# A change to a kernel

A Trainium2 kernel in raw Bass. Each change is traced through the code before it is run; then its result is given, and at the end why.

## The inputs

From the reference program:

~~~python
D_MODEL = 1024
BATCH = 1
SEQ = 512
DEPTH = 2
GRID_W = 64
CTX_LEN = 256
N_EVEN = (DEPTH + 1) // 2
N_ODD = DEPTH // 2
MLA_HEADS = 8
MLA_Q_RANK = 384
MLA_KV_RANK = 256
MLA_NOPE = 64
MLA_ROPE = 32
MLA_V = 64
MLA_QK = MLA_NOPE + MLA_ROPE
GQA_HEADS = 8
GQA_KV_HEADS = 2
GQA_DIM = 64
EVEN_SPLITS = (MLA_Q_RANK, MLA_KV_RANK, MLA_ROPE, GQA_HEADS * GQA_DIM,
               GQA_KV_HEADS * GQA_DIM, GQA_KV_HEADS * GQA_DIM)
EVEN_IN = sum(EVEN_SPLITS)
EVEN_MIX = MLA_HEADS * MLA_V + GQA_HEADS * GQA_DIM
MLSTM_HEADS = 8
MLSTM_QK = 64
MLSTM_V = 128
MLSTM_CONV = 3
MLSTM_CHUNK = 64
ODD_SPLITS = (2 * MLSTM_HEADS * MLSTM_QK, MLSTM_HEADS * MLSTM_V, MLSTM_HEADS * MLSTM_V, 4 * MLSTM_HEADS)
ODD_IN = sum(ODD_SPLITS)
D_FF = 2816
FFN_CONV = 3
Q_BLOCK = 128
ROPE_THETA = 10000.0
EPS = 1e-6
CHUNK = 64
N_A_LAYERS = DEPTH // 2
N_B_LAYERS = DEPTH - N_A_LAYERS
D_RNN = D_MODEL
N_LRU_BLOCKS = 8
LRU_BLOCK = D_RNN // N_LRU_BLOCKS
CONV_WIDTH = 4
LRU_C = 8.0
N_HEADS = 8
def setup_inputs(seed=0):
    out = dict(first_inputs(seed))
    for name, value in second_inputs(seed + 1).items():
        if name != "x":
            out[name + "_2"] = value
    return out
def setup_inputs(seed=0):
    import zlib
    import numpy as np
    out = dict(_drawn_inputs(seed))
    spreads = {}
    factors = {'norm1_g': 3.262,
     'ffn_conv_b': 7.068,
     'mla_qa_g': 8.0,
     'mla_kva_g': 7.062,
     'mla_q_g': 8.0,
     'mla_k_g': 8.0,
     'gqa_q_g': 8.0,
     'gqa_k_g': 8.0,
     'ml_conv_b': 7.579,
     'ml_out_g': 2.991,
     'ffn1_norm_2': 4.966,
     'ffn2_norm_2': 5.804,
     'mix_norm_2': 3.497,
     'rec_b_a_2': 8.0,
     'rec_b_x_2': 8.0,
     'kv_norm_2': 4.44,
     'k_norm_2': 8.0,
     'q_norm_2': 8.0,
     'lambda_q1_2': 6.787,
     'lambda_q2_2': 12.041,
     'sub_norm_2': 131.707}
    for name, (base, spread) in spreads.items():
        noise = np.random.default_rng([zlib.crc32(name.encode()), seed]).standard_normal(out[name].shape)
        drawn = base * np.exp(spread * noise) if base else spread * noise
        out[name] = __import__('jax').numpy.asarray(drawn.astype(out[name].dtype))
    for name, factor in factors.items():
        out[name] = (out[name] * factor).astype(out[name].dtype)
    return out
~~~

## The kernel

This version passes the check below. Parts that the changes do not touch are left out, as marked.

~~~python
from contextlib import ExitStack
import numpy as np
import concourse.bass as bass
from concourse import mybir
F32 = mybir.dt.float32
F32R = mybir.dt.float32r
ALU = mybir.AluOpType
ACT = mybir.ActivationFunctionType
AX = mybir.AxisListType
P = 128
D = 1024
KT = 8
NL = 512
NC = 256
NT = NC + NL
FT = 22
EPS = 1e-6
# ... lines 18 to 24 left out
    at, n = {}, 0
# ... lines 26 to 35 left out
        at[name] = (n, k)
# ... lines 37 to 55 left out
    at, n = {}, 0
    for name, k in CONSTS:
        at[name] = (n, k)
# ... lines 59 to 66 left out
        at = 0
# ... lines 68 to 89 left out
class Signal:
    def __init__(self, sem):
        self.sem, self.base = sem, 0
    def at(self, n):
        return (self.sem, self.base + n) if n > 0 else None
    def past(self, n):
        self.base += n
class Program:
    def __init__(self, engine):
        self.engine, self.seen = engine, {}
    def wait_ge(self, token):
        if token is not None and self.seen.get(id(token[0]), 0) < token[1]:
            self.seen[id(token[0])] = token[1]
# ... lines 103 to 113 stand in the diff
        return before
class Pair:
    def __init__(self, hi, lo):
        self.hi, self.lo = hi, lo
    def k(self, i):
        return self.hi[:, i, :], self.lo[:, i, :]
class Kernel:
    def __init__(self, nc, scope, weights, consts):
        self.nc, self.scope, self.weights, self.consts = nc, scope, weights, consts
        self.T, self.A, self.V, self.G, self.S = nc.tensor, nc.scalar, nc.vector, nc.gpsimd, nc.sync
# ... lines 124 to 137 left out
        self.ident, self.ones, self.bones = (self.CONST[:, 128 * i:128 * i + 128] for i in range(3))
        self.ps = scope.enter_context(nc.psum_tensor("ps", [P, 8, 512], F32))
        self.banks = Banks(self.ps, 7)
        self.x_ready = [None] * KT
        self.xc_ready = [None] * KT
        self.arena = []
        self.fetched = 0
    def alloc(self, scope, *shape, dt=F32):
        self.names += 1
        return scope.enter_context(self.nc.sbuf_tensor(f"t{self.names}", [P, *shape], dt))
    def alloc_pair(self, scope, *shape):
        return Pair(self.alloc(scope, *shape, dt=F32R), self.alloc(scope, *shape, dt=F32R))
    def event(self, name):
        if name not in self.events:
            self.events[name] = self.spare.pop(0) if self.spare else \
                Signal(self.scope.enter_context(self.nc.semaphore("s_" + name)))
        return self.events[name]
# ... lines 155 to 157 left out
    def vec(self, name, i=0):
        o = VEC_AT[name][0] + i
        return self.VEC[:, o:o + 1]
# ... lines 161 to 163 left out
    def eps(self, value):
        return self.SM[:, 0:1] if value == EPS else self.SM[:, 1:2]
# ... lines 166 to 172 left out
class Stream:
    def __init__(self, k, ring, pairs):
        self.k, self.ring, self.pairs, self.plan = k, ring, pairs, split_plan()
        self.raw = k.alloc(k.scope, ring, SLOT)
# ... lines 177 to 181 left out
        self.used = {}
# ... lines 183 to 201 left out
    def split_hi(self, upto):
        k = self.k
        while self.hi_next <= min(upto, len(self.plan) - 1):
            n = self.hi_next
            self.hi_next += 1
            s, o, f = n % self.ring, n % self.pairs, self.size(n)
            k.act.wait_ge(self.landed[s].at(16 * (n // self.ring + 1)))
            k.act.wait_ge(self.used[n - self.pairs] if n >= self.pairs else None)
            k.A.activation(self.hi[:, o, 0:f], self.raw[:, s, 0:f], ACT.Copy).then_inc(self.hi_done.sem, 1)
    def split_lo(self, upto):
        k = self.k
        while self.lo_next <= min(upto, len(self.plan) - 1):
            n = self.lo_next
            self.lo_next += 1
            s, o, f = n % self.ring, n % self.pairs, self.size(n)
            k.dve.wait_ge(self.hi_done.at(n + 1))
            k.V.tensor_tensor(self.lo[:, o, 0:f], self.raw[:, s, 0:f], self.hi[:, o, 0:f].bitcast(F32),
                              ALU.subtract).then_inc(self.lo_done.sem, 1)
    def operand(self, n, name, i, k=8):
        assert self.plan[n] == (name, i), (n, name, i, self.plan[n])
        self.order.append(("weight", n))
        self.k.pe.wait_ge(self.lo_done.at(n + 1))
        f, o = self.size(n), n % self.pairs
        return Pair(self.hi[:, o, 0:f].rearrange("p (k n) -> p k n", k=k),
                    self.lo[:, o, 0:f].rearrange("p (k n) -> p k n", k=k))
class Ada:
    def __init__(self, k, stream):
        self.k, self.stream = k, stream
        self.chunk, self.rows, self.cols, self.added = (k.event("ada_" + n) for n in ("chunk", "rows", "cols", "added"))
        self.count = 0
        self.when = {}
        self.bank = {}
        self.count_events()
# ... lines 235 to 242 left out
    def ready(self, layer, part):
        return self.added.at(self.when[12 * layer + 2 * part + 1])
# ... lines 245 to 271 left out
        b, before = k.banks.take(self.added.at(self.when[g - 1] + 1 if g else 1))
        self.bank[g] = b
# ... lines 274 to 313 left out
def dense(k, out, w, h, kts, ready=None):
    for i, kt in enumerate(kts):
        if ready is not None:
            k.pe.wait_ge(ready(kt))
        wh, wl = w.k(i)
        hh, hl = h(kt)
        k.T.matmul(out, wh, hh, start=(i == 0), stop=False)
        k.T.matmul(out, wh, hl, start=False, stop=False)
        ins = k.T.matmul(out, wl, hh, start=False, stop=(i == len(kts) - 1))
    return ins
class Segment:
    def __init__(self, x, ready, n, at, pair, gain, shift=None):
        self.x, self.ready, self.n, self.at, self.pair, self.gain, self.shift = x, ready, n, at, pair, gain, shift
class Norm:
    def __init__(self, k, segs, gains=(), arena=True):
        self.k, self.segs, self.gains = k, segs, gains
        self.sq, self.sm, self.sd, self.rs, self.xn, self.hh, self.hl = (
            k.event("norm_" + n) for n in ("square", "sum", "root", "rstd", "scaled", "hi", "lo"))
        self.arena = list(k.arena)
        self.back = segs[::-1]
        self.bank = []
    def ready(self, si):
        return lambda kt: self.hl.at(8 * si + kt + 1)
# ... lines 337 to 377 left out
        at = [(s, 8 * si + kt, kt) for si, s in enumerate(self.segs) for kt in range(KT)]
# ... lines 379 to 395 left out
    def end(self):
        n = 8 * len(self.segs)
        for s in (self.sq, self.sm, self.xn, self.hh, self.hl):
            s.past(n)
        for s in (self.sd, self.rs):
            s.past(len(self.segs))
class Heads:
    def __init__(self, k, tiles, rows, ones, count, turn=None, turn_rows=None, cos=None, sin=None, loaded=()):
        self.k, self.tiles, self.rows, self.ones, self.count = k, tiles, rows, ones, count
        self.turn, self.turn_rows, self.cos, self.sin, self.loaded = turn, turn_rows, cos, sin, loaded
        self.sq, self.ss, self.sd, self.rc, self.sc, self.rt, self.part, self.fin = (
            k.event("head_" + n) for n in ("square", "sum", "root", "rstd", "scaled", "turned", "part", "out"))
        self.r = {}
        for t, tile in enumerate(tiles):
            if tile["rope"]:
                self.r[t] = len(self.r)
        self.sum_bank, self.turn_bank = {}, {}
# ... lines 413 to 421 left out
        m = self.tiles[t]["mid"]
# ... lines 423 to 427 left out
        b, before = k.banks.take(self.sd.at(t + 1))
# ... lines 429 to 437 left out
        b, before = k.banks.take(self.part.at(2 * self.r[t] + 1))
        self.turn_bank[t] = b
# ... lines 440 to 444 left out
    def act_square(self, t):
        k, tile = self.k, self.tiles[t]
        for x in tile["ready"]:
            k.act.wait_ge(x)
        k.act.wait_ge(self.done(t - 2))
        k.A.activation(self.a(t)[self.rows, :], tile["src"]()[self.rows, :], ACT.Square).then_inc(self.sq.sem, 1)
    def act_root(self, t):
        if not 0 <= t < len(self.tiles):
            return
        k, n = self.k, self.tiles[t]["n"]
        k.act.wait_ge(self.ss.at(t + 1))
        k.A.activation(self.b(t)[self.rows, :], self.sum_bank[t][self.rows, 0:n], ACT.Sqrt,
                       bias=k.eps(EPS)[self.rows, :], scale=1.0 / self.count).then_inc(self.sd.sem, 1)
# ... lines 458 to 466 left out
        for rows, out in outs:
            ins = k.V.scalar_tensor_tensor(out=out, in0=tile["src"]()[rows, :], scalar=tile["gain"][rows, :],
                                           in1=b[rows, :], op0=ALU.mult, op1=ALU.mult)
# ... lines 470 to 482 left out
        for rows, out in self.tiles[t]["out"]:
            ins = k.V.tensor_tensor(out, q[rows, :], u[rows, :], ALU.add)
        ins.then_inc(self.fin.sem, 1)
    def end(self):
        n = len(self.tiles)
        for s in (self.sq, self.ss, self.sd, self.rc, self.sc):
            s.past(n)
        self.rt.past(len(self.r))
        self.part.past(2 * len(self.r))
        self.fin.past(len(self.r))
# ... lines 493 to 501 left out
        silu, eps = k.event("c_silu"), k.event("eps")
# ... lines 503 to 527 left out
        k.arena = [ada.chunk.at(16)]
def ffn(k, up, down, pairs, norm, conv, scale, scale_ready=None, ada=None, first_slot=0):
    st, segs = k.stream, norm.segs
# ... lines 531 to 533 left out
    steps, at, c = [], 0, st.n
# ... lines 535 to 538 left out
        at = min(k1 + 1, FT)
# ... lines 540 to 659 left out
    k.arena = [dd.at(24 * ns)]
    st.n = c
# ... lines 662 to 679 left out
        norm = Norm(k, segs, [k.ada.ready(layer, 4)])
        ffn(k, up, down, pairs[1::2], norm, layer, lambda m, si: k.mod(layer, 5, m, si), k.ada.ready(layer, 5), ada)
def half_ffn(k, up, down, gain, first=0):
    with ExitStack() as scope:
        pairs = [k.alloc_pair(scope, KT, NL), k.alloc_pair(scope, HID, NL)]
        norm = Norm(k, [Segment(k.X, k.x_ready, NL, 0, pairs[0], lambda kt: k.vec(gain, first + kt))])
        ffn(k, up, down, pairs[1:], norm, None, lambda m, si: 0.5)
class ProjectOut:
    def __init__(self, k, name, mixes, ready, scale, scale_ready):
        self.k, self.name, self.mixes, self.ready, self.scale, self.scale_ready = k, name, mixes, ready, scale, scale_ready
        self.done, self.res = k.event("out_done"), k.event("out_residual")
        self.c, self.ns, self.bank = k.stream.n, len(mixes), {}
    def pe(self):
        k, st = self.k, self.k.stream
# ... lines 694 to 702 left out
    def act(self):
        for m in range(8):
            self.k.stream.split_hi(self.c + m + 2)
# ... lines 706 to 718 left out
    def end(self):
        k = self.k
        k.arena = [self.done.at(8 * self.ns)]
        k.stream.n += 8
        self.done.past(8 * self.ns)
        self.res.past(8 * self.ns)
class TokenRows:
    def __init__(self, k, name, blocks, out, parts=1):
        self.k, self.name, self.blocks, self.out, self.parts = k, name, blocks, out, parts
        self.step, self.done, self.kept = k.event("rows_step"), k.event("rows_done"), k.event("rows_kept")
        self.c, self.nb, self.bank = k.stream.n, len(blocks), {}
    def pe(self, ready=None, between=None):
        k, st, nb = self.k, self.k.stream, self.nb
# ... lines 732 to 771 left out
    def dve(self, between=None):
        for q in range(8):
            self.k.stream.split_lo(self.c + q + 2)
            if between:
                between(q)
    def ready(self):
        return self.kept.at(2 * self.nb)
    def end(self):
        self.k.stream.n += 8
        self.step.past(6)
        self.done.past(2 * self.nb)
        self.kept.past(2 * self.nb)
class Units:
    def __init__(self, k, units, probs, turned, causal=False, ready=(), values_ready=(), free=(),
                 result=None, after=None):
        self.k, self.units, self.probs, self.turned, self.causal = k, units, probs, turned, causal
        self.ready, self.values_ready, self.free, self.result, self.after = ready, values_ready, free, result, after
        (self.sc, self.mx, self.neg, self.zero, self.ex, self.tn, self.ea, self.ed, self.rc, self.pv, self.fin) = (
            k.event("unit_" + n) for n in ("scores", "max", "shift", "zero", "exp", "turned", "kept_a", "kept_b",
                                            "recip", "values", "result"))
# ... lines 792 to 794 left out
        self.before = {}
# ... lines 796 to 801 left out
    def pe_program(self):
        k, units = self.k, self.units
        n = len(units)
        before = [k.banks.swap(b, None) for b in range(8)]
# ... lines 806 to 816 left out
    def pe_scores(self, i):
        k, u = self.k, self.units[i]
        s, nk = 2 * (i % 2), u["nk"]
# ... lines 820 to 827 left out
    def pe_turn(self, i):
# ... lines 829 to 838 left out
    def pe_values(self, i):
# ... lines 840 to 844 left out
        k.pe.wait_ge(self.fin.at(i - 1))
# ... lines 846 to 852 left out
    def act_program(self):
# ... lines 854 to 856 left out
        for i in range(n + 3):
# ... lines 858 to 861 left out
            if self.after and 0 <= i - 3 < n:
                self.after(i - 3)
    def act_keep(self, i):
        k, nk = self.k, min(self.units[i]["nk"], 384)
        k.act.wait_ge(self.tn.at(i + 1))
        k.act.wait_ge(self.pv.at(i - len(self.turned) + 1))
        k.A.activation(self.o(i)[:, 0:nk], k.ps[:, 4, 0:nk], ACT.Copy).then_inc(self.ea.sem, 1)
    def act_exp(self, i):
        k, nk, m, p = self.k, self.units[i]["nk"], self.small(i), self.p(i)
        s, u_scale = 2 * (i % 2), self.units[i]["scale"]
# ... lines 872 to 880 stand in the diff
                           accum_out=m[:, 2:3]).then_inc(self.ex.sem, 1)
        else:
            k.A.activation(p[:, 0:nk].rearrange("p (a n) -> p a n", a=2), k.ps[:, s:s + 2, 0:nk // 2], ACT.Exp,
                           bias=m[:, 1:2], scale=u_scale, accum_out=m[:, 2:3]).then_inc(self.ex.sem, 1)
    def pool_program(self):
        k = self.k
        for t in self.free:
            k.pool.wait_ge(t)
        for i, u in enumerate(self.units):
            k.pool.wait_ge(self.tn.at(i - len(self.probs) + 1))
            k.G.memset(self.p(i)[0:64, u["nk"] - 64:u["nk"]], 0.0).then_inc(self.zero.sem, 1)
    def dve_program(self):
# ... lines 893 to 895 left out
        for i in range(n + 3):
# ... lines 897 to 900 left out
            if 0 <= i - 3 < n:
                k.dve.wait_ge(self.pv.at(i - 3 + 1))
                k.dve.wait_ge(self.rc.at(i - 3 + 1))
                self.result(i - 3, k.ps[:, 6 + (i - 3) % 2, :], self.small(i - 3)).then_inc(self.fin.sem, 1)
    def dve_keep(self, i):
        k, nk, m = self.k, self.units[i]["nk"], self.small(i)
        if nk > 384:
            k.dve.wait_ge(self.tn.at(i + 1))
            k.dve.wait_ge(self.pv.at(i - len(self.turned) + 1))
            k.V.tensor_copy(self.o(i)[:, 384:nk], k.ps[:, 5, 0:nk - 384]).then_inc(self.ed.sem, 1)
        k.dve.wait_ge(self.ex.at(i + 1))
        k.V.reciprocal(m[:, 3:4], m[:, 2:3]).then_inc(self.rc.sem, 1)
    def dve_max(self, i):
        k, nk, m = self.k, self.units[i]["nk"], self.small(i)
        s = 2 * (i % 2)
        k.dve.wait_ge(self.sc.at(i + 1))
        if self.causal:
            k.V.tensor_reduce(m[0:64, 0:1], k.ps[0:64, s, 0:nk - 64], AX.X, ALU.max)
            k.V.tensor_reduce(m[64:128, 0:1], k.ps[64:128, s, 0:nk], AX.X, ALU.max).then_inc(self.mx.sem, 1)
        elif nk <= 512:
            k.V.tensor_reduce(m[:, 0:1], k.ps[:, s, 0:nk], AX.X, ALU.max).then_inc(self.mx.sem, 1)
# ... lines 922 to 928 stand in the diff
        last = [(0, self.ex), (2, self.ex), (4, self.ea), (6, self.fin), (7, self.fin)]
        for b, s in last:
            k.banks.free[b] = s.at(n)
        k.banks.free[1] = k.banks.free[3] = self.ex.at(n)
        k.banks.free[5] = self.ed.at(self.wide[-1])
        for s in (self.sc, self.mx, self.neg, self.ex, self.tn, self.ea, self.rc, self.pv, self.fin):
# ... lines 935 to 938 left out
def even_mixer(k):
    st, ada = k.stream, k.ada
    spans = ((NC, NL), (0, NC))
    with ExitStack() as base:
# ... lines 943 to 946 left out
        VG = k.alloc(base, 6, 128)
# ... lines 948 to 962 left out
        with ExitStack() as scope:
            H = k.alloc_pair(scope, KT, NL)
# ... lines 965 to 973 left out
            tiles = []
            for i in range(6, 11):
                for si, (off, n) in enumerate(spans):
# ... lines 977 to 982 left out
                    tiles.append(dict(src=lambda i=i, si=si, n=n: bank[(i, si)][:, 0:n], ready=[pj.at(2 * i + si + 1)],
                                      n=n, mid=None, out=out, rope=si == 0,
                                      gain=k.vec("gqa_q_g" if i < 10 else "gqa_k_g")))
# ... lines 986 to 1075 left out
        cbank, at = [], []
# ... lines 1077 to 1079 left out
        normed = {(a, latent[j][3]): e + 1 for e, (j, a, _, _) in enumerate(at)}
# ... lines 1081 to 1123 left out
        with ExitStack() as scope:
# ... lines 1125 to 1133 left out
            for kind in range(2):
                for h in range(8):
                    for si, (off, n) in enumerate(spans):
                        t = len(tiles)
                        dst = K[0:96, h, off:off + n] if kind == 0 else (QL, QC)[si][0:96, h, :]
                        tiles.append(dict(
                            src=(lambda dst=dst: dst) if kind == 0 else (lambda t=t, n=n: bank[t][0:96, 0:n]),
                            ready=[mk.at(t + 1), kc.at(t + 1)] if kind == 0 else [mp.at(t + 1)], n=n, mid=dst,
                            out=[(slice(64, 96), dst[64:96, :])] if si == 0 else [(slice(0, 96), dst)], rope=si == 0,
                            gain=k.vec("mla_k_g" if kind == 0 else "mla_q_g")))
# ... lines 1144 to 1182 left out
            def act_program():
# ... lines 1184 to 1196 left out
                for tb in range(6):
                    heads.act_root(31 + tb)
                    k.act.wait_ge(vd.at(tb + 1))
                    k.A.activation(V[:, tb, :], bank[("v", tb)], ACT.Copy).then_inc(vk.sem, 1)
            def pool_program():
                for t in t_kr + t_heads:
                    k.pool.wait_ge(t)
                k.pool.wait_ge(h_free)
                for t in range(16):
                    off, n = spans[t % 2]
                    k.G.tensor_copy(K[64:96, t // 2, off:off + n], KR[64:96, off:off + n]).then_inc(kc.sem, 1)
# ... lines 1208 to 1219 left out
            pool_program()
            dve_program()
            t_mla = [heads.fin.at(16), heads.sc.at(32)]
            c_free, t_vm = vd.at(6), vk.at(6)
            heads.end()
            for s, n in ((mp, 32), (mk, 16), (kc, 16), (vd, 6), (vk, 6)):
                s.past(n)
            units = []
            for h in range(8):
                for si, nk in ((0, NT), (1, NC)):
# ... lines 1230 to 1236 stand in the diff
                for si, nk in ((0, NT), (1, NC)):
# ... lines 1238 to 1244 stand in the diff
                           ready=t_mla + t_heads + [ada.rows.at(12)], values_ready=[t_vm, t_v], free=[c_free],
                           result=lambda i, b, m: k.V.tensor_scalar(units[i]["dst"], b[:, 0:64], m[:, 3:4], None, ALU.mult))
            attend.pe_program()
            attend.act_program()
            attend.dve_program()
            t_mix = attend.fin.at(len(units))
            attend.end()
        with ExitStack() as scope:
            M = k.alloc_pair(scope, KT, NL)
# ... lines 1254 to 1269 left out
            def act_program():
                for i, (blocks, mix, kt) in enumerate(jobs):
                    n = 128 * len(blocks)
                    k.act.wait_ge(tn.at(i + 1))
                    k.A.activation(mix.hi[:, kt, :], bank[i][:, 0:n], ACT.Copy).then_inc(hh.sem, 1)
# ... lines 1275 to 1288 left out
class RowScale:
    def __init__(self, k, HT, count, eps, summed):
        self.k, self.HT, self.count, self.eps, self.summed = k, HT, count, eps, summed
        self.root, self.rstd, self.by_act, self.by_dve = (k.event("rows_" + n) for n in ("root", "rstd", "act", "dve"))
    def tile(self, q, h):
        return self.HT[:, q, h * 128:(h + 1) * 128], self.k.SM[:, 32 + 8 * q + h:33 + 8 * q + h]
    def act(self):
        k, c = self.k, self.k.SM[:, 32:64]
        k.act.wait_ge(self.summed)
        k.A.activation(c, c, ACT.Sqrt, bias=k.eps(self.eps), scale=1.0 / self.count).then_inc(self.root.sem, 1)
        k.act.wait_ge(self.rstd.at(1))
        for q in range(4):
            for h in range(0, 8, 2):
                v, r = self.tile(q, h)
                k.A.activation(v, v, ACT.Copy, scale=r).then_inc(self.by_act.sem, 1)
    def dve(self):
        k, c = self.k, self.k.SM[:, 32:64]
        k.dve.wait_ge(self.root.at(1))
        k.V.reciprocal(c, c).then_inc(self.rstd.sem, 1)
        k.dve.wait_ge(self.rstd.at(1))
        for q in range(4):
            for h in range(1, 8, 2):
                v, r = self.tile(q, h)
                k.V.tensor_scalar(v, v, r, None, ALU.mult).then_inc(self.by_dve.sem, 1)
    def done(self):
        return [self.by_act.at(16), self.by_dve.at(16)]
    def end(self):
        self.root.past(1)
        self.rstd.past(1)
        self.by_act.past(16)
        self.by_dve.past(16)
def odd_mixer(k):
    st, ada = k.stream, k.ada
    spans = ((NC, NL), (0, NC))
    wo, bo = VEC_AT["ml_conv_w"][0], VEC_AT["ml_conv_b"][0]
    with ExitStack() as base:
        KK = k.alloc(base, 4, NT)
        QQ = k.alloc(base, 4, NL)
        V = k.alloc(base, 6, 8 * 129)
        O = k.alloc(base, 8, NL)
        G = k.alloc(base, NT)
        F = k.alloc(base, NT)
        M = k.alloc(base, NL)
# ... lines 1332 to 1537 left out
            def pool_program():
                for t in k.arena:
                    k.pool.wait_ge(t)
                k.G.memset(VH[:, :, 128:129], 1.0).then_inc(v1.sem, 1)
# ... lines 1542 to 1555 left out
        with ExitStack() as scope:
            HT = k.alloc(scope, 4, 1024)
# ... lines 1558 to 1651 left out
                def act_square(n):
                    if n < 0:
                        return
                    h, q = 2 * (n // 8) + n % 8 // 4, n % 4
                    k.act.wait_ge(fin.at(n + 1))
                    k.act.wait_ge(sq.at(n))
                    k.A.activation(SQ[:, :], HT[:, q, h * 128:(h + 1) * 128], ACT.Square,
                                   accum_out=k.SM[:, 32 + 8 * q + h:33 + 8 * q + h]).then_inc(sq.sem, 1)
# ... lines 1660 to 1799 left out
def recurrent(k):
    st = k.stream
    wo, bo, lo = (VEC_AT[n][0] for n in ("rec_conv_w_2", "rec_conv_b_2", "rec_lambda_2"))
    with ExitStack() as base:
# ... lines 1804 to 1870 left out
            def pool_program():
                for m in range(8):
                    k.pool.wait_ge(gs.at(2 * m + 2))
                    k.G.tensor_tensor(BX[:, m, :], BX[:, m, :], REC[:, m, :], ALU.mult).then_inc(xb.sem, 1)
# ... lines 1875 to 1943 left out
        with ExitStack() as scope:
# ... lines 1945 to 1947 left out
            def act_program():
                k.act.wait_ge(h_free)
                for m in range(8):
                    k.act.wait_ge(md.at(m + 1))
                    k.A.activation(MX.hi[:, m, :], GATE[:, m, :], ACT.Copy).then_inc(hh.sem, 1)
# ... lines 1953 to 1963 left out
                                          ALU.subtract).then_inc(hl.sem, 1)
                out.dve()
            out.pe()
            act_program()
            dve_program()
# ... lines 1969 to 2014 stand in the diff
    table, turn = k.alloc(scope, 1024), k.alloc(scope, 128)
    return table, turn[:, :], [k.fetch(table[:, :], k.const("rope_2")), k.fetch(turn[:, :], k.const("rot_2"))]
def shared_kv(k, KS, VS):
# ... lines 2018 to 2051 stand in the diff
        lam_bank = []
        neg_lam, q_gain, o_gain = LM[:, 4:5], LM[:, 5:6], LM[:, 6:7]
        def lambda_pe():
            b, before = k.banks.take(le.at(1))
            lam_bank.append(b)
            k.pe.wait_ge(lp.at(1))
            k.pe.wait_ge(before)
            k.T.matmul(b[:, 0:2], k.ones[0:64, :], LM[0:64, 0:2], start=True, stop=True).then_inc(ld.sem, 1)
        def lambda_act():
            k.act.wait_ge(ld.at(1))
            k.A.activation(LM[:, 2:4], lam_bank[0][:, 0:2], ACT.Exp).then_inc(le.sem, 1)
        def lambda_dve():
            k.V.tensor_tensor(LM[0:64, 0:2], k.VEC[0:64, cols[0]:cols[0] + 2], k.VEC[0:64, cols[2]:cols[2] + 2], ALU.mult)\
                .then_inc(lp.sem, 1)
            k.dve.wait_ge(le.at(1))
            k.V.tensor_tensor(LM[:, 4:5], LM[:, 3:4], LM[:, 2:3], ALU.subtract).then_inc(lv.sem, 1)
            k.dve.wait_ge(lv.at(1))
            k.V.tensor_scalar(LM[:, 4:5], LM[:, 4:5], -LAMBDA_INIT, None, ALU.add).then_inc(lv.sem, 1)
            k.V.tensor_scalar(LM[:, 5:6], k.vec("q_norm_2"), 0.125, None, ALU.mult).then_inc(lv.sem, 1)
            k.V.tensor_scalar(LM[:, 6:7], k.vec("sub_norm_2"), 1.0 - LAMBDA_INIT, None, ALU.mult).then_inc(lv.sem, 1)
            k.dve.wait_ge(lv.at(4))
        with ExitStack() as scope:
# ... lines 2074 to 2105 stand in the diff
            probs = [k.alloc(scope, NL) for _ in range(3)]
            turned = [k.alloc(scope, NT) for _ in range(3)]
            units = []
            for h in range(8):
# ... lines 2110 to 2116 stand in the diff
            def result(i, b, m):
                dst = units[i]["dst"]
                if i % 2 == 0:
                    return k.V.tensor_scalar(dst, b[:, 0:128], m[:, 3:4], None, ALU.mult)
                k.V.tensor_scalar(m[:, 4:5], m[:, 3:4], neg_lam, None, ALU.mult).then_inc(lamr.sem, 1)
                k.dve.wait_ge(lamr.at(i // 2 + 1))
                k.dve.wait_ge(attend.fin.at(i))
                return k.V.scalar_tensor_tensor(out=dst, in0=b[:, 0:128], scalar=m[:, 4:5], in1=dst, op0=ALU.mult,
                                                op1=ALU.add)
            def square(i):
                if i % 2:
                    h, q = i // 8, i // 2 % 4
                    k.act.wait_ge(attend.fin.at(i + 1))
# ... lines 2130 to 2136 stand in the diff
            attend.dve_program()
            t_sq = sq.at(32)
            inner_free = [attend.fin.at(64)]
            attend.end()
            sq.past(32)
            lamr.past(32)
        scaled = RowScale(k, HT, 128.0, SUB_EPS, t_sq)
        MX = k.alloc_pair(base, KT, NL)
        tn, hh, hl = (k.event("mix_" + n) for n in ("turned", "hi", "lo"))
        out = ProjectOut(k, "wo", [MX], lambda si, kt: hl.at(kt + 1), lambda m, si: 1.0, None)
        banks = []
# ... lines 2148 to 2158 left out
        def act_program():
            k.act.wait_ge(t_lam)
# ... lines 2161 to 2185 left out
    st, ada = k.stream, k.ada
# ... lines 2187 to 2204 left out
        k.stream = Stream(k, RING, RING)
# ... lines 2206 to 2217 left out
        k.banks.turns = 8
# ... lines 2219 to 2376 left out
~~~

## The check

Each version is built for the chip and then run in the instruction-level simulator with its race detector on. The run must end, and the outputs must be finite and agree with the reference within bounds. A version can fail by a data race, a semaphore race, a deadlock, NaN or inf, wrong values, a read of memory that it has not written, or a refusal by the build. The simulator fills memory that was never written with NaN and refuses most reads of bytes that still belong to an earlier tile.

## Change 1, to the kernel above

~~~diff
--- before.py
+++ after.py
@@ -103,11 +103,18 @@
             self.engine.wait_ge(token[0], token[1])
 class Banks:
     def __init__(self, ps, turns):
-        self.ps, self.turns, self.turn, self.free = ps, turns, 0, [None] * 8
+        self.ps, self.turns, self.turn, self.free, self.held = ps, turns, 0, [None] * 8, None
     def take(self, until):
+        if self.turn == self.held:
+            self.turn = (self.turn + 1) % self.turns
         b = self.turn
         self.turn = (b + 1) % self.turns
         return self.ps[:, b, :], self.swap(b, until)
+    def hold(self, until):
+        b = self.turn
+        bank = self.take(until)
+        self.held = b
+        return bank
     def swap(self, b, until):
         before = self.free[b]
         self.free[b] = until
@@ -872,9 +879,9 @@
         k.act.wait_ge(self.tn.at(i - len(self.probs) + 1))
         k.act.wait_ge(self.neg.at(i + 1))
         if self.causal:
-            k.A.activation(p[0:64, 0:nk - 64], k.ps[0:64, s, 0:nk - 64], ACT.Exp, bias=m[0:64, 1:2], scale=u_scale,
+            k.A.activation(p[0:64, 0:nk - 64], k.ps[0:64, s, 0:nk - 64], ACT.Exp, bias=m[0:64, 1:2], scale=u_scale[0:64, :],
                            accum_out=m[0:64, 2:3])
-            k.A.activation(p[64:128, 0:nk], k.ps[64:128, s, 0:nk], ACT.Exp, bias=m[64:128, 1:2], scale=u_scale,
+            k.A.activation(p[64:128, 0:nk], k.ps[64:128, s, 0:nk], ACT.Exp, bias=m[64:128, 1:2], scale=u_scale[64:128, :],
                            accum_out=m[64:128, 2:3]).then_inc(self.ex.sem, 1)
         elif nk <= 512:
             k.A.activation(p[:, 0:nk], k.ps[:, s, 0:nk], ACT.Exp, bias=m[:, 1:2], scale=u_scale,
@@ -922,7 +929,7 @@
         else:
             k.V.tensor_reduce(m[:, 0:1], k.ps[:, s:s + 2, 0:nk // 2], AX.XY, ALU.max).then_inc(self.mx.sem, 1)
         k.dve.wait_ge(self.mx.at(i + 1))
-        k.V.tensor_scalar(m[:, 1:2], m[:, 0:1], -self.units[i]["scale"], None, ALU.mult).then_inc(self.neg.sem, 1)
+        k.V.tensor_scalar(m[:, 1:2], m[:, 0:1], self.units[i]["shift"], None, ALU.mult).then_inc(self.neg.sem, 1)
     def end(self):
         n = len(self.units)
         k = self.k
@@ -1230,7 +1237,7 @@
                     for qb in range((4, 2)[si]):
                         tb = qb + (2 if si == 0 else 0)
                         units.append(dict(q=(QL, QC)[si][0:96, h, qb * 128:(qb + 1) * 128], k=K[0:96, h, 0:nk], nk=nk,
-                                          v=lambda c, h=h: V[:, c, 64 * h:64 * h + 64], scale=96.0 ** -0.5,
+                                          v=lambda c, h=h: V[:, c, 64 * h:64 * h + 64], scale=96.0 ** -0.5, shift=-96.0 ** -0.5,
                                           dst=MT[:, tb, 64 * h:64 * h + 64]))
             for h in range(8):
                 rows, g = slice(64 * (h % 2), 64 * (h % 2) + 64), h // 4
@@ -1238,7 +1245,7 @@
                     for qb in range((4, 2)[si]):
                         tb = qb + (2 if si == 0 else 0)
                         units.append(dict(q=GR[rows, h // 2, tb * 128:(tb + 1) * 128], k=KG[rows, g, 0:nk], nk=nk,
-                                          v=lambda c, g=g: VG[:, c, 64 * g:64 * g + 64], scale=0.125,
+                                          v=lambda c, g=g: VG[:, c, 64 * g:64 * g + 64], scale=0.125, shift=-0.125,
                                           dst=MT[:, tb, 512 + 64 * h:576 + 64 * h]))
             attend = Units(k, units, [CP[:, 768 * i:768 * i + 768] for i in range(2)],
                            [CP[:, 1536 + 768 * i:2304 + 768 * i] for i in range(3)],
@@ -1969,46 +1976,55 @@
             out.end()
             for s in (md, hh, hl):
                 s.past(8)
-class HeadProjection:
-    def __init__(self, k, name, norm, h, gain, out, table, turn, loaded):
-        self.k, self.name, self.norm, self.h = k, name, norm, h
-        self.done, self.c, self.bank = k.event("qk_done"), k.stream.n, {}
-        tiles = [dict(src=lambda m=m: self.bank[m], ready=[self.done.at(m + 1)], n=NL, mid=None,
-                      out=[(slice(0, P), out[:, m, :])], rope=True, gain=gain) for m in range(8)]
-        self.heads = Heads(k, tiles, slice(0, P), k.bones, 64, turn, slice(0, P), table[:, 0:512], table[:, 512:1024],
-                           loaded)
-    def pe(self):
+class RopedHeads:
+    def __init__(self, k, scope, name, norm, h, gain, out, table, turn, loaded):
+        self.k, self.name, self.norm, self.h, self.gain, self.out = k, name, norm, h, gain, out
+        self.table, self.turn, self.loaded = table, turn, loaded
+        self.done, self.sq, self.gn, self.summed, self.rt, self.u, self.cos, self.raw = (
+            k.event("roped_" + n) for n in ("done", "square", "gained", "summed", "turned", "sine", "cosine", "raw"))
+        self.c, self.bank, self.turn_bank = k.stream.n, {}, {}
+        self.SQ, self.QT, self.U = k.alloc(scope, 2, NL), k.alloc(scope, 3, NL), k.alloc(scope, 2, NL)
+    def square(self, m):
+        return self.SQ[:, m % 2, :]
+    def pe_main(self, m):
         k, st = self.k, self.k.stream
-        for m in range(8):
-            w = st.operand(self.c + m, self.name, m)
-            b, before = k.banks.take(self.heads.sc.at(m + 1))
-            self.bank[m] = b
-            k.pe.wait_ge(before)
-            dense(k, b, w, self.h.k, range(KT), self.norm.ready(0)).then_inc(self.done.sem, 1)
-            st.used[self.c + m] = self.done.at(m + 1)
-            self.heads.pe_sum(m - 1)
-            self.heads.pe_turn(m - 2)
-    def act(self):
-        for m in range(8):
-            self.k.stream.split_hi(self.c + m + 2)
-            self.heads.act_root(m - 1)
-            self.heads.act_square(m)
-    def dve(self):
-        for m in range(8):
-            self.k.stream.split_lo(self.c + m + 2)
-            self.heads.dve_scale(m - 1)
-            self.heads.dve_turn(m - 2)
-    def pe_rest(self, q):
-        self.heads.pe_sum(7 + q)
-        self.heads.pe_turn(6 + q)
-    def act_rest(self, q):
-        self.heads.act_root(7 + q)
-    def dve_rest(self, q):
-        self.heads.dve_scale(7 + q)
-        self.heads.dve_turn(6 + q)
+        w = st.operand(self.c + m, self.name, m)
+        b, before = k.banks.take(self.gn.at(m + 1))
+        self.bank[m] = b
+        k.pe.wait_ge(before)
+        dense(k, b, w, self.h.k, range(KT), self.norm.ready(0)).then_inc(self.done.sem, 1)
+        st.used[self.c + m] = self.done.at(m + 1)
+    def pe_turn(self, m):
+        k = self.k
+        b, before = k.banks.take(self.u.at(m + 1))
+        self.turn_bank[m] = b
+        for t in self.loaded:
+            k.pe.wait_ge(t)
+        k.pe.wait_ge(before)
+        k.pe.wait_ge(self.gn.at(m + 1))
+        k.T.matmul(b, self.turn, self.QT[:, m % 3, :], start=True, stop=True).then_inc(self.rt.sem, 1)
+    def act(self, m):
+        k = self.k
+        k.act.wait_ge(self.done.at(m + 1))
+        k.act.wait_ge(self.summed.at(m - 1))
+        k.A.activation(self.square(m), self.bank[m], ACT.Square).then_inc(self.sq.sem, 1)
+        k.act.wait_ge(self.raw.at(m - 2))
+        k.A.activation(self.QT[:, m % 3, :], self.bank[m], ACT.Copy, scale=self.gain).then_inc(self.gn.sem, 1)
+    def pool(self, m):
+        k, q = self.k, self.QT[:, m % 3, :]
+        k.pool.wait_ge(self.rt.at(m + 1))
+        k.G.tensor_tensor(q, q, self.table[:, 0:512], ALU.mult).then_inc(self.cos.sem, 1)
+    def dve(self, m):
+        k, u = self.k, self.U[:, m % 2, :]
+        k.dve.wait_ge(self.rt.at(m + 1))
+        k.V.tensor_tensor(u, self.turn_bank[m], self.table[:, 512:1024], ALU.mult).then_inc(self.u.sem, 1)
+        k.dve.wait_ge(self.u.at(m + 1))
+        k.dve.wait_ge(self.cos.at(m + 1))
+        k.V.tensor_tensor(self.out(m), self.QT[:, m % 3, :], u, ALU.add).then_inc(self.raw.sem, 1)
     def end(self):
-        self.heads.end()
-        self.done.past(8)
+        self.k.stream.n = max(self.k.stream.n, self.c + 8)
+        for s in (self.done, self.sq, self.gn, self.summed, self.rt, self.u, self.cos, self.raw):
+            s.past(8)
 def rope_half(k, scope):
     for t in k.arena:
         k.act.wait_ge(t)
@@ -2018,34 +2034,103 @@
     with ExitStack() as scope:
         H = k.alloc_pair(scope, KT, NL)
         table, turn, loaded = rope_half(k, scope)
+        Z = k.alloc(scope, 32)
+        SPREAD = k.alloc(scope, 16, 64)
+        RK = k.alloc(scope, NL)
         norm = Norm(k, [Segment(k.X, k.x_ready, NL, 0, H, lambda kt: k.vec("kv_norm_2", kt))])
-        keys = HeadProjection(k, "wk", norm, H, k.vec("k_norm_2"), KS, table, turn, loaded)
+        keys = RopedHeads(k, scope, "wk", norm, H, k.vec("k_norm_2"), lambda m: KS[:, m, :], table, turn, loaded)
         k.stream.n += 8
         rows = TokenRows(k, "wv", [(H, 128 * i) for i in range(4)], lambda c, tb: VS[:, tb, 512 * c:512 * c + 512])
+        made, root, rstd, spread, kf = (k.event("keys_" + n) for n in ("patterns", "root", "rstd", "spread", "normed"))
+        sums, before_sums = k.banks.hold(root.at(1))
+        spread_bank = {}
+        def pe_sum(m):
+            k.pe.wait_ge(before_sums)
+            k.pe.wait_ge(made.at(4))
+            k.pe.wait_ge(keys.sq.at(m + 1))
+            k.T.matmul(sums[0:16, :], Z[:, 14 - 2 * m:30 - 2 * m], keys.square(m), start=(m == 0), stop=(m == 7))\
+                .then_inc(keys.summed.sem, 1)
+        def pe_rest(x):
+            if x == 0:
+                pe_sum(7)
+                keys.pe_turn(7)
+            for m in spread_at(x):
+                b, before = k.banks.take(kf.at(m + 1))
+                spread_bank[m] = b
+                k.pe.wait_ge(before)
+                k.pe.wait_ge(rstd.at(1))
+                k.T.matmul(b, SPREAD[0:16, 2 * m:2 * m + 2, :].rearrange("p a n -> p (a n)"), RK[0:16, :], start=True,
+                           stop=True).then_inc(spread.sem, 1)
+        def spread_at(x):
+            return {3: (0, 1, 2), 5: (3, 4, 5), 7: (6, 7)}.get(x, ())
         def pe_program():
             norm.pe()
-            keys.pe()
-            rows.pe(None, keys.pe_rest)
+            for m in range(8):
+                keys.pe_main(m)
+                if m:
+                    pe_sum(m - 1)
+                    keys.pe_turn(m - 1)
+            rows.pe(None, pe_rest)
+        def act_rest(x):
+            if x == 1:
+                k.act.wait_ge(keys.summed.at(8))
+                k.A.activation(RK[0:16, :], sums[0:16, :], ACT.Sqrt, bias=k.eps(EPS)[0:16, :], scale=1.0 / 64)\
+                    .then_inc(root.sem, 1)
         def act_program():
             norm.act()
-            keys.act()
-            rows.act(keys.act_rest)
+            for m in range(8):
+                k.stream.split_hi(keys.c + m + 2)
+                keys.act(m)
+            rows.act(act_rest)
+        def pool_program():
+            for t in norm.arena:
+                k.pool.wait_ge(t)
+            k.G.memset(Z[:, :], 0.0).then_inc(made.sem, 1)
+            k.pool.wait_ge(made.at(1))
+            k.G.memset(Z[0:64, 14:15], 1.0).then_inc(made.sem, 1)
+            k.G.memset(Z[64:128, 15:16], 1.0).then_inc(made.sem, 1)
+            k.G.tensor_copy(SPREAD[0:16, :, :], k.ident[0:16, 0:16].unsqueeze(2).broadcast_to([16, 16, 64]))\
+                .then_inc(made.sem, 1)
+            for t in loaded:
+                k.pool.wait_ge(t)
+            for m in range(8):
+                keys.pool(m)
+        def dve_rest(x):
+            if x == 0:
+                keys.dve(7)
+            if x == 1:
+                k.dve.wait_ge(root.at(1))
+                k.V.reciprocal(RK[0:16, :], RK[0:16, :]).then_inc(rstd.sem, 1)
+            for m in spread_at(x):
+                k.dve.wait_ge(spread.at(m + 1))
+                k.dve.wait_ge(keys.raw.at(m + 1))
+                k.V.tensor_tensor(KS[:, m, :], KS[:, m, :], spread_bank[m], ALU.mult).then_inc(kf.sem, 1)
         def dve_program():
             norm.dve()
-            keys.dve()
-            rows.dve(keys.dve_rest)
+            for t in loaded:
+                k.dve.wait_ge(t)
+            for m in range(8):
+                k.stream.split_lo(keys.c + m + 2)
+                if m:
+                    keys.dve(m - 1)
+            rows.dve(dve_rest)
         pe_program()
         act_program()
+        pool_program()
         dve_program()
-        k.keys_ready, k.values_ready = keys.heads.fin.at(8), rows.ready()
-        k.arena = [rows.done.at(8), keys.heads.fin.at(8)]
+        k.banks.held = None
+        k.keys_ready, k.values_ready = kf.at(8), rows.ready()
+        k.arena = [rows.done.at(8), kf.at(8)]
         rows.end()
         keys.end()
         norm.end()
+        for s, n in ((made, 4), (root, 1), (rstd, 1), (spread, 8), (kf, 8)):
+            s.past(n)
 def diff_attention(k, KS, VS):
     with ExitStack() as base:
         Q = k.alloc(base, 8, NL)
         HT = k.alloc(base, 4, 1024)
+        RQ = k.alloc(base, 2, 4, 16)
         LM = k.SM[:, 64:72]
         cols = [VEC_AT[x][0] for x in ("lambda_q1_2", "lambda_q2_2", "lambda_k1_2", "lambda_k2_2")]
         lp, ld, le, lv = (k.event("lambda_" + n) for n in ("product", "sum", "exp", "value"))
@@ -2074,32 +2159,65 @@
             H = k.alloc_pair(scope, KT, NL)
             table, turn, loaded = rope_half(k, scope)
             norm = Norm(k, [Segment(k.X, k.x_ready, NL, 0, H, lambda kt: k.vec("mix_norm_2", 8 + kt))])
-            queries = HeadProjection(k, "wq", norm, H, q_gain, Q, table, turn, loaded)
+            queries = RopedHeads(k, scope, "wq", norm, H, q_gain, lambda m: Q[:, m, :], table, turn, loaded)
+            root, rstd = k.event("queries_root"), k.event("queries_rstd")
+            pair = k.bones[:, 0:128:64]
+            sums, before_sums = k.banks.hold(root.at(1))
+            def pe_sum(m):
+                k.pe.wait_ge(before_sums)
+                k.pe.wait_ge(queries.sq.at(m + 1))
+                for q in range(4):
+                    ins = k.T.matmul(sums[:, 16 * q + 2 * m:16 * q + 2 * m + 2], queries.square(m)[:, 128 * q:128 * q + 128],
+                                     pair, start=True, stop=True)
+                ins.then_inc(queries.summed.sem, 1)
             def pe_program():
                 lambda_pe()
                 norm.pe()
-                queries.pe()
-                for q in range(2):
-                    queries.pe_rest(q)
+                for m in range(9):
+                    if m < 8:
+                        queries.pe_main(m)
+                    if m:
+                        pe_sum(m - 1)
+                        queries.pe_turn(m - 1)
             def act_program():
                 lambda_act()
                 norm.act()
-                queries.act()
-                queries.act_rest(0)
+                k.act.wait_ge(lv.at(4))
+                for m in range(8):
+                    k.stream.split_hi(queries.c + m + 2)
+                    queries.act(m)
+                k.act.wait_ge(queries.summed.at(8))
+                k.A.activation(RQ[:, 0, :, :].rearrange("p a b -> p (a b)"), sums[:, 0:64], ACT.Sqrt, bias=k.eps(EPS),
+                               scale=1.0 / 64).then_inc(root.sem, 1)
+            def pool_program():
+                for t in loaded:
+                    k.pool.wait_ge(t)
+                for m in range(8):
+                    queries.pool(m)
             def dve_program():
                 lambda_dve()
                 norm.dve()
-                queries.dve()
-                for q in range(2):
-                    queries.dve_rest(q)
+                for t in loaded:
+                    k.dve.wait_ge(t)
+                for m in range(9):
+                    if m < 8:
+                        k.stream.split_lo(queries.c + m + 2)
+                    if m:
+                        queries.dve(m - 1)
+                r, n = (RQ[:, i, :, :].rearrange("p a b -> p (a b)") for i in range(2))
+                k.dve.wait_ge(root.at(1))
+                k.V.reciprocal(r, r).then_inc(rstd.sem, 1)
+                k.dve.wait_ge(rstd.at(1))
+                k.V.tensor_scalar(n, r, -1.0, None, ALU.mult).then_inc(rstd.sem, 1)
             pe_program()
             act_program()
+            pool_program()
             dve_program()
-            t_q, t_lam = queries.heads.fin.at(8), lv.at(4)
-            k.stream.n += 8
+            k.banks.held = None
+            t_q, t_rq, t_lam = queries.raw.at(8), rstd.at(2), lv.at(4)
             queries.end()
             norm.end()
-            for s, n in ((lp, 1), (ld, 1), (le, 1), (lv, 4)):
+            for s, n in ((lp, 1), (ld, 1), (le, 1), (lv, 4), (root, 1), (rstd, 2)):
                 s.past(n)
         sq = k.event("diff_square")
         with ExitStack() as scope:
@@ -2110,7 +2228,9 @@
                 for q in range(4):
                     for comp in range(2):
                         r = slice(64 * comp, 64 * comp + 64)
-                        units.append(dict(q=Q[r, h, q * 128:(q + 1) * 128], k=KS[r, h, :], nk=128 * (q + 1), scale=1.0,
+                        units.append(dict(q=Q[r, h, q * 128:(q + 1) * 128], k=KS[r, h, :], nk=128 * (q + 1),
+                                          scale=RQ[:, 0, q, 2 * h + comp:2 * h + comp + 1],
+                                          shift=RQ[:, 1, q, 2 * h + comp:2 * h + comp + 1],
                                           v=lambda c, h=h: VS[:, c, h * 128:(h + 1) * 128],
                                           dst=HT[:, q, h * 128:(h + 1) * 128]))
             lamr = k.event("diff_lambda")
@@ -2130,7 +2250,7 @@
                     k.A.activation(k.TMP[:, 0, 0:128], units[i]["dst"], ACT.Square,
                                    accum_out=k.SM[:, 32 + 8 * q + h:33 + 8 * q + h]).then_inc(sq.sem, 1)
             attend = Units(k, units, probs, turned, causal=True, ready=[t_q, k.keys_ready],
-                           values_ready=[k.values_ready], free=[t_q], result=result, after=square)
+                           values_ready=[k.values_ready], free=[t_q, t_rq], result=result, after=square)
             attend.pe_program()
             attend.act_program()
             attend.pool_program()
~~~

### Trace

1. Hunks in order.
   - `Banks`: new `held`, `hold()`; `take` skips the held bank.
   - `act_exp`: the causal branch slices `u_scale` as an AP.
   - `dve_max`: uses `units[i]["shift"]`.
   - Even mixer: both unit lists gain a float `shift`.
   - `HeadProjection` becomes `RopedHeads`: 8 `roped_` semaphores, `SQ` (2 slots), `QT` (3), `U` (2), Pool joins.
   - `shared_kv`: `Z`, `SPREAD`, `RK`, a held sums bank, 5 `keys_` semaphores, spread matmuls inside the `wv` rows.
   - `diff_attention`: `RQ` in base, a held bank, 2 semaphores, per-row scale and shift in the units, `free=[t_q, t_rq]`.

2. Banks. In `hold`, `held` is None, so `take` returns bank b and the ring then skips b. `held` returns to None after the programs are emitted. The bank's token is `root.at(1)`, posted by the ACT Sqrt that reads the sums, so the next taker waits for the reader. `before_sums` is waited on in `pe_sum`. Nothing is missing here.

3. Does the algebra hold? The RMS factor is one number per 64-wide head and token, so it commutes with the rotation. Keys: rotate gain·k, then multiply by the spread reciprocal. Queries: the factor is per token, and tokens are the partitions of the scores, so it can be the activation `scale`. It is positive, so `m[:,1]` = max·(−rstd) is the right shift. `q_gain` still carries 0.125. `-96.0 ** -0.5` parses as −(96^−0.5). Both even-mixer dicts have `shift`. Values agree.

4. Key sums. `Z[:, 14 - 2 * m:30 - 2 * m]`: m=0 puts column 14 at row 0 and 15 at row 1; m=3 starts at 8, giving rows 6 and 7; m=7 starts at 0, giving rows 14 and 15. Width 30 ≤ 32. Start at m=0, stop at m=7, alone in the held bank, so no other group's start clears its bits. `SPREAD[p,a,n]` = δ(p,a), so columns 2m, 2m+1 yield row 2m for partitions 0–63 and 2m+1 for 64–127. Correct.

5. Query sums. lhsT is 128 tokens of SQ and rhs is `bones[:, 0:128:64]`, [128,2]. Output column 16q+2m reaches 62..63 at q=3, m=7, so all 64 columns read by Sqrt are written. Every matmul has start=True in one bank. The Trainium skill's PSUM page says only bits are cleared, and data outside the output stays; nothing accumulates across these. `RQ[:,0,q,2h+comp]` matches the order.

6. `RopedHeads` slots. SQ: m waits `summed.at(m - 1)`, the sum of m−2. QT: m waits `raw.at(m - 2)`, the final DVE add of m−3. For m=5, slot 2 last held m=2; raw 3 is its add. PE reads QT after gn, Pool rewrites it after rt, DVE reads it after cos: a full chain. U slot m%2 was read by DVE's add m−2; a later wait, `u.at(m)` at trip m−1, follows that add on the same FIFO. PE's later sum waits sq, so both ACT reads of the main bank finish before its reuse at gn.

7. New operands. Pool touches only QT, table, Z, SPREAD and ident, all SBUF. DVE's `u` and kf multiplies have one PSUM input each. Copy with an AP scale already occurs in `RowScale`. `u_scale[0:64, :]` starts at partition 0 and `[64:128]` at 64, matching input and bias. Pool reads `ident` with no load wait in this `pool_program`, only `norm.arena`; those tokens come from completed PE work of an earlier stage. The constant load lies in left-out lines, so this rests on them. No fault is shown.

8. Z is memset, waited on with `made.at(1)`, then its one-columns are written; PE waits `made.at(4)`, the full count. RK: ACT Sqrt, DVE reciprocal after root, PE after rstd. ACT waits the arena in `rope_half`. For QT and U the later engines inherit that through gn and rt.

9. Gain for queries is `LM[:,5:6]`, written by DVE; ACT now reads it. `k.act.wait_ge(lv.at(4))` precedes the loop, and `lambda_dve` does not depend on later ACT work beyond le. Closed.

10. Does DVE read `RQ[:,1]` stale? The second rstd op has a DVE wait after it, on `t_rq`, which is `rstd.at(2)`, through `free=[t_q, t_rq]`. Before the first shift use, DVE runs two reduces and waits `mx.at(1)`, which comes after that op in order. The VectorE page says one intervening DVE op removes the stale read, and here there is also a completion wait. ACT reads `RQ[:,0]` only after neg, later still. Closed.

11. Reuse of the queries scope by probs and turned: rstd 2 follows root, which follows summed 8; raw 8 covers table, QT and U. Pool waits on both, and ACT comes behind neg. For keys, `kf.at(8)` covers SPREAD, RK and Z, and `rows.done.at(8)` covers H.

12. Engine order, keys. At m=4 PE runs main(4), sum(3), turn(3). ACT's act(4) needs done 5, summed 3, raw 2. DVE's dve(3) needs rt 4, after split_lo(c+6), whose hi half ACT issues before act(4). All point backward. The last pair, sum(7) and turn(7), is in `pe_rest(0)`; ACT's root waits at x=1, DVE's reciprocal at x=1, PE's first spread at x=3.

13. Could spreads block on row banks? With 8 turns less the held one the ring is 7. Taking four row banks per half: r0–r3, turn 7, s0, s1, then s2 reuses r0, needing its eviction. The second rows take r1–r3 and turn 7's bank. At x=5, s3–s5 reuse s0–s2, freed by kf 1–3. At x=7, s6 and s7 reuse r4 and r5. This is safe if `between` comes after the matmuls of each trip and eviction on ACT does not need a later PE step. `TokenRows.pe` and most of its `act` are left out; the counts `step` 6 and `done` 8 fit two halves of four trips. With 7 turns, s5 would meet r4 unfinished, but `k.banks.turns = 8` is set in the main body; its place relative to `shared_kv` is not shown.

14. Counters: rows.c is n+8, rows.end gives n+16, and `max` in `keys.end` leaves it. For queries the old `+= 8` is replaced by `max(n, c + 8)`. Tokens are taken before `past`. Each new semaphore has one incrementing engine. Semaphore and SBUF totals cannot be formed from the printed lines; `RQ` adds only 512 bytes and the new scratch lives in scopes.

15. No fault is shown. The riskiest new access is `shift`/`scale` from `RQ`, closed by `k.dve.wait_ge(self.mx.at(i + 1))` and ACT's neg wait. The remaining risk is a slot deadlock among banks inside the rows, resting on left-out lines. The forecast is a pass, with deadlock the next likeliest.

Verdict before the run: it passes the check (chance of passing: 79 in 100).

### Result

The version passed the check. It also gave the right result on a Trainium2 chip.

## Why change 1 passed

A near version deadlocked:

~~~text
DeadlockException: Deadlock detected!
simulate(): machine quiescent with 12 timeline(s) still parked — deadlock:
  Core 0: PE waits for ACT, ACT waits for PE.
  Core 0: PE is stuck at I-22486 (EventSemaphore, just before kernel.py:1998): s_cell_values (Sem207) is 32 and must be >= 33. ACT I-22931 (Activation, kernel.py:2070) would add 1, but comes 18 instructions after I-22900, where ACT is stuck.
  Core 0: ACT is stuck at I-22900 (EventSemaphore, just before kernel.py:2003): s_cell_weights_spread (Sem198) is 12 and must be >= 13. PE I-22513 (Matmult, kernel.py:322) would add 1, but comes 26 instructions after I-22486, where PE is stuck; 11 more instructions would add to it.
[cut]
~~~

From that version to this one:

~~~diff
--- before.py
+++ after.py
@@ -104,9 +104,16 @@
 class Banks:
     def __init__(self, ps, turns):
-        self.ps, self.turns, self.turn, self.free = ps, turns, 0, [None] * 8
+        self.ps, self.turns, self.turn, self.free, self.held = ps, turns, 0, [None] * 8, None
     def take(self, until):
+        if self.turn == self.held:
+            self.turn = (self.turn + 1) % self.turns
         b = self.turn
         self.turn = (b + 1) % self.turns
         return self.ps[:, b, :], self.swap(b, until)
+    def hold(self, until):
+        b = self.turn
+        bank = self.take(until)
+        self.held = b
+        return bank
     def swap(self, b, until):
         before = self.free[b]
@@ -2036,5 +2043,5 @@
         rows = TokenRows(k, "wv", [(H, 128 * i) for i in range(4)], lambda c, tb: VS[:, tb, 512 * c:512 * c + 512])
         made, root, rstd, spread, kf = (k.event("keys_" + n) for n in ("patterns", "root", "rstd", "spread", "normed"))
-        sums, before_sums = k.banks.take(root.at(1))
+        sums, before_sums = k.banks.hold(root.at(1))
         spread_bank = {}
         def pe_sum(m):
@@ -2056,5 +2063,5 @@
                            stop=True).then_inc(spread.sem, 1)
         def spread_at(x):
-            return {3: (0, 1), 4: (2, 3), 5: (4, 5), 6: (6, 7)}.get(x, ())
+            return {3: (0, 1, 2), 5: (3, 4, 5), 7: (6, 7)}.get(x, ())
         def pe_program():
             norm.pe()
@@ -2112,4 +2119,5 @@
         pool_program()
         dve_program()
+        k.banks.held = None
         k.keys_ready, k.values_ready = kf.at(8), rows.ready()
         k.arena = [rows.done.at(8), kf.at(8)]
@@ -2155,5 +2163,5 @@
             root, rstd = k.event("queries_root"), k.event("queries_rstd")
             pair = k.bones[:, 0:128:64]
-            sums, before_sums = k.banks.take(root.at(1))
+            sums, before_sums = k.banks.hold(root.at(1))
             def pe_sum(m):
                 k.pe.wait_ge(before_sums)
@@ -2206,4 +2214,5 @@
             pool_program()
             dve_program()
+            k.banks.held = None
             t_q, t_rq, t_lam = queries.raw.at(8), rstd.at(2), lv.at(4)
             queries.end()
~~~

The place most easily broken is the long-lived sums bank in `shared_kv`. Eight `pe_sum` matmuls fill it, and only after `keys.summed.at(8)` does ACT read it and post `root`. Its token is thus `root.at(1)`, which PE must not wait for until its eighth sum is issued.

The near version took this bank with a plain `take`, so the ring returned to it mid-loop. The message shows PE just before the `pe_turn` matmul, on a semaphore at 32 that must reach 33, and only the root Sqrt activation would add that 1. (`event` hands out spare semaphores, so the `s_cell_` names are old ones.) ACT stands before the Square of `act`, wanting 13 with 12 posted, and the next `dense` would add it.

The count dates the stall. The increments still due are 1 + 11 = 12: four key projections and eight query projections. So four key projections were done: PE had run `pe_main(3)` and `pe_sum(2)`, and `pe_turn(2)` had taken the sums bank. ACT could not reach Sqrt without projection 4, nor PE issue it.

`hold` records the bank and `if self.turn == self.held` steps past it, until `k.banks.held = None`. The rule comes from the code: the ring must not hand a bank out again while its release depends on later work of its taker.

The trace in hindsight. The forecast was right. Step 2 decided it: "the ring then skips b" names the line that matters, but the step closes on tokens, "the next taker waits for the reader". It never asks what happens if that taker is PE inside the same loop, which is the near version's deadlock. Step 15 named `RQ` as riskiest and placed the deadlock doubt in the row banks, not in the sums bank.

Step 7 on `ident` and step 13 on `TokenRows` and `turns` rested on left-out lines. The pass closes the deadlock doubt of step 13 for this schedule.

To carry over. When a change keeps one bank of a round-robin ring open across a loop, count the takes until the ring returns to it, and check that its release does not depend on later work of the engine that would wait there.
